# A change to a kernel

A Trainium2 kernel in Tile. Each change is traced through the code before it is run; then its result is given, and at the end why.

## The reference

~~~python
import jax, jax.numpy as jnp
from jax import lax
import numpy as np
D_MODEL = 1024
BATCH = 1
SEQ = 4096
DEPTH = 1
DEC_BATCH = 8
DEC_SEQ = 16
PAST_LEN = 1024
CHUNK = 64
MIX_WIDTH = D_MODEL
POOL_WINDOWS = (2, 4, 8, 16)
POOL_GROUP_DIM = D_MODEL // 16
POOL_WIDTH = len(POOL_WINDOWS) * POOL_GROUP_DIM
POOL_HIST = max(POOL_WINDOWS) - 1
CONV_WIDTH = 3 * D_MODEL // 8
CONV_K = 3
CONV_HIST = CONV_K - 1
GMLP_WIDTH = 3 * D_MODEL // 8
GMLP_HEADS = 6
GMLP_HEAD_DIM = GMLP_WIDTH // GMLP_HEADS
GMLP_CHUNK = 128
SPLIT_SIZES = (POOL_WIDTH, POOL_WIDTH,
               CONV_WIDTH, CONV_WIDTH, CONV_WIDTH, CONV_WIDTH,
               GMLP_WIDTH, GMLP_WIDTH, GMLP_WIDTH)
PROJ_WIDTH = sum(SPLIT_SIZES)
EPS = 1e-6
kernel_name = "hybrid_pool_conv_gmlp_stream_step"
def rmsnorm(x, g):
    x32 = x.astype(jnp.float32)
    y = x32 * lax.rsqrt(jnp.mean(x32 * x32, axis=-1, keepdims=True) + EPS)
    return (y * g.astype(jnp.float32)).astype(x.dtype)
def layernorm(x, g, b):
    x32 = x.astype(jnp.float32)
    mu = jnp.mean(x32, axis=-1, keepdims=True)
    var = jnp.mean(jnp.square(x32 - mu), axis=-1, keepdims=True)
    y = (x32 - mu) * lax.rsqrt(var + EPS)
    return (y * g.astype(jnp.float32) + b.astype(jnp.float32)).astype(x.dtype)
def pool_mix(p, hist, pos0, w_pool, pool_scale):
    L = p.shape[1]
    full = jnp.concatenate([hist, p], axis=1)
    cs = jnp.cumsum(full.astype(jnp.float32), axis=1)
    cs = jnp.pad(cs, ((0, 0), (1, 0), (0, 0)))
    pos = pos0 + jnp.arange(L, dtype=jnp.int32)
    outs = []
    for g, w in enumerate(POOL_WINDOWS):
        sl = slice(g * POOL_GROUP_DIM, (g + 1) * POOL_GROUP_DIM)
        wsum = cs[:, POOL_HIST + 1:, sl] - cs[:, POOL_HIST + 1 - w:POOL_HIST + 1 - w + L, sl]
        cnt = jnp.minimum(pos + 1, w).astype(jnp.float32)
        d = (wsum / cnt[None, :, None]).astype(p.dtype) - p[..., sl]
        outs.append(jnp.einsum('bld,de->ble', d, w_pool[g]))
    out = jnp.concatenate(outs, axis=-1) * pool_scale
    return out, full[:, -POOL_HIST:]
def conv_mix(q, hist, w_conv):
    L = q.shape[1]
    full = jnp.concatenate([hist, q], axis=1)
    out = sum(w_conv[k] * full[:, k:k + L] for k in range(CONV_K))
    return out, full[:, -CONV_HIST:]
def gmlp_mix(u, v, w_s, b_s):
    B, L, _ = v.shape
    n = min(L, GMLP_CHUNK)
    blk = jnp.arange(n) // CHUNK
    mask = blk[None, :] <= blk[:, None]
    w = jnp.where(mask[None], w_s[:, :n, :n], 0)
    vh = v.reshape(B, L // n, n, GMLP_HEADS, GMLP_HEAD_DIM)
    mixed = jnp.einsum('hts,bcshd->bcthd', w, vh) + b_s[:, :n].T[None, None, :, :, None]
    return u * mixed.reshape(B, L, GMLP_WIDTH)
def layer(x, c, pool_hist, conv_hist, pos0, norm_g, w_ada, b_ada, w_in, w_pool, pool_scale,
          w_conv, v_norm_g, v_norm_b, w_s, b_s, w_out):
    mod = jax.nn.silu(c) @ w_ada + b_ada
    shift, scale, gate = jnp.split(mod, 3, axis=-1)
    h = rmsnorm(x, norm_g) * (1 + scale[:, None]) + shift[:, None]
    z = h @ w_in
    p, z_pool, gb, gc, hx, z_conv, u, v, z_gmlp = jnp.split(
        z, list(np.cumsum(SPLIT_SIZES)[:-1]), axis=-1)
    y_pool, new_pool = pool_mix(p, pool_hist, pos0, w_pool, pool_scale)
    y_conv, new_conv = conv_mix(gc * hx, conv_hist, w_conv)
    vn = layernorm(v, v_norm_g, v_norm_b)
    y_gmlp = gmlp_mix(u, vn, w_s, b_s)
    y = jnp.concatenate([y_pool * jax.nn.silu(z_pool),
                         gb * y_conv * jax.nn.silu(z_conv),
                         y_gmlp * jax.nn.silu(z_gmlp)], axis=-1) @ w_out
    return x + gate[:, None] * y, new_pool, new_conv, vn
def setup_inputs(seed: int = 0) -> dict:
    key = jax.random.key(seed)
    ks = jax.random.split(key, 20)
    nrm = lambda k, s, sc: jax.random.normal(k, s, jnp.float32) * sc
    D = D_MODEL
    return {
        "x_prompt": nrm(ks[0], (BATCH, SEQ, D), 1.0),
        "x_sample": nrm(ks[1], (DEC_BATCH, DEC_SEQ, D), 1.0),
        "state_pool": nrm(ks[2], (DEPTH, DEC_BATCH, POOL_HIST, POOL_WIDTH), 1.0),
        "state_conv": nrm(ks[3], (DEPTH, DEC_BATCH, CONV_HIST, CONV_WIDTH), 1.0),
        "c_prompt": nrm(ks[4], (BATCH, D), 1.0),
        "c_sample": nrm(ks[5], (DEC_BATCH, D), 1.0),
        "norm_g": 1.0 + nrm(ks[6], (DEPTH, D), 0.05),
        "w_ada": nrm(ks[7], (DEPTH, D, 3 * D), 0.5 * D ** -0.5),
        "b_ada": nrm(ks[8], (DEPTH, 3 * D), 0.02),
        "w_in": nrm(ks[9], (DEPTH, D, PROJ_WIDTH), D ** -0.5),
        "w_pool": nrm(ks[10], (DEPTH, len(POOL_WINDOWS), POOL_GROUP_DIM, POOL_GROUP_DIM), POOL_GROUP_DIM ** -0.5),
        "pool_scale": 1.0 + nrm(ks[11], (DEPTH, POOL_WIDTH), 0.1),
        "w_conv": nrm(ks[12], (DEPTH, CONV_K, CONV_WIDTH), CONV_K ** -0.5),
        "v_norm_g": 1.0 + nrm(ks[13], (DEPTH, GMLP_WIDTH), 0.05),
        "v_norm_b": nrm(ks[14], (DEPTH, GMLP_WIDTH), 0.02),
        "w_s": nrm(ks[15], (DEPTH, GMLP_HEADS, GMLP_CHUNK, GMLP_CHUNK), GMLP_CHUNK ** -0.5),
        "b_s": 1.0 + nrm(ks[16], (DEPTH, GMLP_HEADS, GMLP_CHUNK), 0.1),
        "w_out": nrm(ks[17], (DEPTH, MIX_WIDTH, D), MIX_WIDTH ** -0.5),
        "final_norm_g": 1.0 + nrm(ks[18], (D,), 0.05),
    }
def reference(x_prompt, x_sample, state_pool, state_conv, c_prompt, c_sample, norm_g, w_ada, b_ada,
              w_in, w_pool, pool_scale, w_conv, v_norm_g, v_norm_b, w_s, b_s, w_out, final_norm_g):
    xp, xs = x_prompt, x_sample
    zero_pool = jnp.zeros((xp.shape[0], POOL_HIST, POOL_WIDTH), xp.dtype)
    zero_conv = jnp.zeros((xp.shape[0], CONV_HIST, CONV_WIDTH), xp.dtype)
    pool_p, conv_p, pool_s, conv_s, v_s = [], [], [], [], []
    for l in range(DEPTH):
        params = (norm_g[l], w_ada[l], b_ada[l], w_in[l], w_pool[l], pool_scale[l], w_conv[l],
                  v_norm_g[l], v_norm_b[l], w_s[l], b_s[l], w_out[l])
        xp, npool, nconv, _ = layer(xp, c_prompt, zero_pool, zero_conv, 0, *params)
        pool_p.append(npool)
        conv_p.append(nconv)
        xs, npool, nconv, vrows = layer(xs, c_sample, state_pool[l], state_conv[l], PAST_LEN, *params)
        pool_s.append(npool)
        conv_s.append(nconv)
        v_s.append(vrows)
    y_prompt = rmsnorm(xp, final_norm_g)
    y_sample = rmsnorm(xs, final_norm_g)
    return (y_prompt, y_sample, jnp.stack(pool_p), jnp.stack(conv_p), jnp.stack(pool_s),
            jnp.stack(conv_s), jnp.stack(v_s))
_drawn_inputs = setup_inputs
def setup_inputs(seed=0):
    import zlib
    import numpy as np
    out = dict(_drawn_inputs(seed))
    spreads = {}
    factors = {'state_pool': 3.742, 'pool_scale': 6.36, 'v_norm_b': 2.963, 'b_s': 4.077}
    for name, (base, spread) in spreads.items():
        noise = np.random.default_rng([zlib.crc32(name.encode()), seed]).standard_normal(out[name].shape)
        drawn = base * np.exp(spread * noise) if base else spread * noise
        out[name] = __import__('jax').numpy.asarray(drawn.astype(out[name].dtype))
    for name, factor in factors.items():
        out[name] = (out[name] * factor).astype(out[name].dtype)
    return out
~~~

## The kernel

This version passes the check below.

~~~python
from contextlib import ExitStack
import numpy as np
import concourse.bass as bass
import concourse.tile as tile
from concourse import bass_isa, mybir
from concourse._compat import with_exitstack
from concourse.masks import make_identity
F32 = mybir.dt.float32
F16 = mybir.dt.float16
BF16 = mybir.dt.bfloat16
I32 = mybir.dt.int32
AF = mybir.ActivationFunctionType
ALU = mybir.AluOpType
AX = mybir.AxisListType
RED = bass_isa.ReduceOp
P = 128
D = 1024
KT = D // P
SEQ = 4096
NB = 8
ND = 16
TB = 2
BT = TB * P
NPB = SEQ // BT
EPS = 1e-6
WINDOWS = (2, 4, 8, 16)
HIST = 15
MAGIC = 0x5F3759DF
PARTS = ((0, 0), (0, 1), (1, 0))
COLS = dict(p=0, zp=256, gb=512, gc=896, hx=1280, zc=1664, u=2048, v=2432, zg=2816)
class Blk:
    def __init__(self, i):
        self.i = i
        self.dec = i == NPB
        self.n = P if self.dec else BT
        self.tt = self.n // P
        self.last = i == NPB - 1
@with_exitstack
def trunk_kernel(ctx, tc, x, xs, xT, xsT, cT, wada, bada, badag, ng, win, wout, wpool, pscale, wconv,
                 lng, lnb, lngr, lnbr, wsT, wsS, bsr, bsS, fg, stp, stc, csel, cexp, ccnt, cinv,
                 y, ys, npp, ncp, nps, ncs, nvs):
    nc = tc.nc
    gsd = nc.dram_tensor("gate_s", (P, D), F32, kind="Internal").ap()
    pool = lambda name, bufs, **kw: ctx.enter_context(tc.tile_pool(name=name, bufs=bufs, **kw))
    wts = pool("wts", 1)
    con = pool("con", 1)
    hlp = pool("hlp", 2)
    yfp = pool("yfp", 1)
    xp = pool("xp", 4)
    tp = pool("tp", 2)
    sm = pool("sm", 3)
    psp = pool("psp", 8, space=bass.MemoryType.PSUM)
    def psum(name):
        return psp.tile([P, 512], F32, tag="ps", name=name)
    def pow2(m, inv, s):
        a = sm.tile([P, 1], F32, tag="p2a", name="p2a")
        nc.vector.tensor_scalar(a, m, 1e-30, None, ALU.max)
        b = sm.tile([P, 1], I32, tag="p2b", name="p2b")
        nc.vector.tensor_scalar(b, a.bitcast(I32), 0x7F800000, None, ALU.bitwise_and)
        nc.vector.tensor_scalar(inv, b.bitcast(F32), 2.0 ** -14, None, ALU.mult)
        nc.vector.reciprocal(s, inv)
    def rsqrt(v, n):
        def new(name):
            return temp(name, n) if n > 8 else sm.tile([P, n], F32, tag=name, name=name)
        t = new("rs_t").bitcast(I32)
        nc.vector.tensor_scalar(t, v.bitcast(I32), 1, None, ALU.logical_shift_right)
        r = new("rs_r")
        nc.vector.tensor_scalar(r.bitcast(I32), t, -1, MAGIC, ALU.mult, ALU.add)
        for _ in range(3):
            q = new("rs_q")
            nc.vector.tensor_tensor(q, r, r, ALU.mult)
            nc.vector.tensor_tensor(q, q, v, ALU.mult)
            nc.vector.tensor_scalar(q, q, -0.5, 1.5, ALU.mult, ALU.add)
            r2 = new("rs_r")
            nc.vector.tensor_tensor(r2, r, q, ALU.mult)
            r = r2
        return r
    def allmax(m, name):
        o = sm.tile([P, 1], F32, tag="am_" + name, name="am_" + name)
        nc.gpsimd.partition_all_reduce(o, m, P, RED.max)
        return o
    def split(dst_hi, dst_lo, src, s, pool=False):
        if pool:
            nc.gpsimd.tensor_scalar(dst_hi, src, s, 1.0, ALU.mult, ALU.mult)
        else:
            nc.scalar.activation(dst_hi, src, AF.Identity, scale=s)
        nc.vector.scalar_tensor_tensor(dst_lo, src, s, dst_hi, ALU.mult, ALU.subtract)
    def bound(out, src, junk):
        nc.scalar.activation(junk.bitcast(BF16), src, AF.Abs, accum_out=out)
    def absmax(out, src, axis=AX.X):
        nc.vector.tensor_reduce(out, src, axis, ALU.max, apply_absolute_value=True)
    def temp(name, n, dtype=F32):
        return tp.tile([P, BT], dtype, tag="tt", name=name, bufs=9)[:, :n]
    def wide(name):
        return tp.tile([P, 2 * BT], F32, tag="xk", name=name, bufs=3)
    def seg(ap, f=ND):
        return ap.rearrange("p (s f) -> p s f", f=f)
    ident = con.tile([P, P], F32, name="ident")
    make_identity(nc, ident)
    def load(ap, shape, name):
        t = con.tile(shape, F32, name=name)
        nc.sync.dma_start(t, ap)
        return t
    c_sb = load(cT, [P, KT, 32], "c_sb")
    sel = load(csel, [P, NB + 1], "sel")
    ba = load(bada, [P, 24], "ba")
    g_in = load(ng, [P, KT], "g_in")
    def xrows(k, t):
        return xs if k.dec else x[(k.i * TB + t) * P:(k.i * TB + t + 1) * P, :]
    def load_stats(k):
        ss = sm.tile([P, k.tt], F32, tag="ss", name="ss")
        for t in range(k.tt):
            xt = xp.tile([P, D], F32, tag="x", name="xt")
            nc.sync.dma_start(xt, xrows(k, t))
            nc.scalar.activation(xt, xt, AF.Square, accum_out=ss[:, t:t + 1])
        v = sm.tile([P, k.tt], F32, tag="msq", name="msq")
        nc.vector.tensor_scalar(v, ss, 1.0 / D, EPS, ALU.mult, ALU.add)
        return rsqrt(v, k.tt)
    blocks = [Blk(i) for i in range(NPB + 1)]
    order = [(g, j) for j in range(2) for g in ("gc", "hx", "gb", "zc")] + [("v", 0), ("p", 0), ("p", 1)]
    order += [(g, 2) for g in ("gc", "hx", "gb", "zc")] + [("zp", 0), ("zp", 1)]
    order += [(g, j) for j in range(3) for g in ("u", "zg")]
    width = lambda f: 3 if f[0] == "v" else 1
    slot = {f: sum(map(width, order[:i])) for i, f in enumerate(order)}
    NW, AHEAD = 25, 8
    wall = wts.tile([P, NW + 8, 2 * KT * P], F16, name="wall")
    def parts(at, n):
        return wall[:, at:at + n, :].rearrange("p n c -> p (n c)").rearrange("p (a k c) -> p a k c", a=2, k=KT)
    def raw(at, n=1):
        return wall[:, at:at + n, :].rearrange("p n c -> p (n c)").bitcast(F32).rearrange("p (k c) -> p k c", k=KT)
    def w_load(f):
        for i in range(width(f)):
            nc.sync.dma_start(raw(slot[f] + i + AHEAD), win[COLS[f[0]] // P + f[1] + i])
    nc.scalar.activation(c_sb, c_sb, AF.Silu)
    nc.vector.tensor_scalar(ba[:, 8:16], ba[:, 8:16], 1.0, None, ALU.add)
    def ada_load(ch):
        st = raw(NW + 4 * (ch % 2), 4)
        for q in range(2):
            nc.sync.dma_start(st[:, 4 * q:4 * q + 4, :], wada[ch, :, 4 * q:4 * q + 4, :])
        return st
    def ada_chunk(st):
        ps = psum("ps_ada")
        for k in range(KT):
            j = 32 * (k % 4)
            nc.tensor.matmul(ps[j:j + 32, :], c_sb[:, k, :], st[:, k, :], start=k < 4, stop=k >= 4,
                             tile_position=(0, j))
        t = wide("t_ada")
        nc.scalar.copy(t, ps)
        return t
    Am = con.tile([P, KT, NB + 1], F32, name="Am")
    Bm = con.tile([P, KT, NB + 1], F32, name="Bm")
    ih = con.tile([P, 1], F32, name="ih")
    sh = con.tile([P, 1], F32, name="sh")
    def hprep(b, r):
        n = b.n
        ps = psum("ps_r")
        for t in range(b.tt):
            nc.tensor.transpose(ps[:, t * P:(t + 1) * P], r[:, t:t + 1].broadcast_to([P, P]), ident)
        h = hlp.tile([P, 2, KT, BT], F16, tag="hl", name="h")
        for k2 in range(KT // 2):
            xk = wide("xk")[:, :2 * n].rearrange("p (a b) -> p a b", a=2)
            nc.sync.dma_start(xk, xsT[:, 2 * k2:2 * k2 + 2, :] if b.dec else xT[b.i, :, 2 * k2:2 * k2 + 2, :])
            for e in range(2):
                k = 2 * k2 + e
                t = temp("ht", n)
                hi, lo = h[:, 0, k, :n], h[:, 1, k, :n]
                if not b.dec:
                    A, B = Am[:, k, NB:NB + 1], Bm[:, k, NB:NB + 1]
                    nc.vector.scalar_tensor_tensor(t, xk[:, e, :], A, ps[:, :n], ALU.mult, ALU.mult)
                    nc.scalar.activation(hi, t, AF.Identity, bias=B)
                    nc.vector.scalar_tensor_tensor(lo, t, B, hi, ALU.add, ALU.subtract)
                else:
                    sh3 = [P, NB, ND]
                    A = Am[:, k, 0:NB].unsqueeze(2).broadcast_to(sh3)
                    B = Bm[:, k, 0:NB].unsqueeze(2).broadcast_to(sh3)
                    nc.vector.tensor_tensor(seg(t), seg(xk[:, e, :]), A, ALU.mult)
                    nc.vector.tensor_tensor(t, t, ps[:, :n], ALU.mult)
                    nc.vector.tensor_tensor(seg(t), seg(t), B, ALU.add)
                    nc.scalar.copy(hi, t)
                    nc.vector.tensor_tensor(lo, t, hi, ALU.subtract)
        return h
    def normalise0(x0):
        ones = wide("ones")[:, :P]
        nc.vector.memset(ones, 1.0)
        ps = psum("ps_r")[:, :BT]
        for q in range(2):
            sq = xp.tile([P, 4, BT], F32, tag="x", name="sq")
            nc.scalar.activation(sq, x0[:, 4 * q:4 * q + 4, :], AF.Square)
            for k in range(4):
                nc.tensor.matmul(ps, ones, sq[:, k, :], start=q == 0 and k == 0, stop=q == 1 and k == 3)
        v = temp("msq", BT)
        nc.vector.tensor_scalar(v, ps, 1.0 / D, EPS, ALU.mult, ALU.add)
        r = rsqrt(v, BT)
        nc.vector.tensor_tensor(x0, x0, r.unsqueeze(1).broadcast_to([P, KT, BT]), ALU.mult)
    def hprep0(x0):
        h = hlp.tile([P, 2, KT, BT], F16, tag="hl", name="h")
        for k in range(KT):
            t = x0[:, k, :]
            nc.vector.tensor_scalar(t, t, Am[:, k, NB:NB + 1], Bm[:, k, NB:NB + 1], ALU.mult, ALU.add)
            nc.scalar.copy(h[:, 0, k, :], t)
            (nc.gpsimd if k % 2 else nc.vector).tensor_tensor(h[:, 1, k, :], t, h[:, 0, k, :], ALU.subtract)
        return h
    w_hl, w_inv = {}, {}
    def prep_w(f):
        n = width(f)
        m = sm.tile([P, 3], F32, tag="wm", name="wm")
        w = parts(slot[f], n)
        sts = []
        for i in range(n):
            st = raw(slot[f] + i + AHEAD)
            cols = slice(i * P, (i + 1) * P)
            bound(m[:, i:i + 1], st, w[:, 0, :, cols])
            sts.append((st, cols))
        m1 = m[:, 0:1]
        if n > 1:
            m1 = sm.tile([P, 1], F32, tag="wm1", name="wm1")
            nc.vector.tensor_reduce(m1, m[:, 0:n], AX.X, ALU.max)
        inv = con.tile([P, 1], F32, name=f"winv_{f[0]}{f[1]}")
        s = sm.tile([P, 1], F32, tag="ws", name="ws")
        pow2(allmax(m1, "w"), inv, s)
        for i, (st, cols) in enumerate(sts):
            split(w[:, 0, :, cols], w[:, 1, :, cols], st, s, pool=(slot[f] + i) % 4 > 0)
        w_hl[f], w_inv[f] = w, inv
    def prep_next():
        if len(w_hl) < len(order):
            prep_w(order[len(w_hl)])
    def small_weights():
        g = {}
        g["wpool"] = load(wpool, [P, 2, P], "wpool_sb")
        g["pscale"] = load(pscale, [P, 2], "pscale_sb")
        g["wconv"] = load(wconv, [P, 3, 3], "wconv_sb")
        g["stc"] = load(stc, [P, 3, NB, 2], "stc_sb")
        g["cinv"] = load(cinv, [P, 2], "cinv_sb")
        g["ccnt"] = load(ccnt, [P, 2, ND], "ccnt_sb")
        lg = load(lng, [P, 6], "lng_sb")
        lb = load(lnb, [P, 6], "lnb_sb")
        g["qh"] = con.tile([P, 3, 2], F32, name="qh")
        g["ph"] = con.tile([P, 2, HIST], F32, name="ph")
        nc.vector.memset(g["qh"], 0.0)
        nc.vector.memset(g["ph"], 0.0)
        g["lg"], g["lb"] = lg, lb
        return g
    def mixer(g, dec):
        st = xp.tile([P, 6, P], F32, tag="x", name="st_ws")
        nc.sync.dma_start(st, wsS if dec else wsT)
        if not dec:
            nc.vector.memset(st[64:128, :, 0:64], 0.0)
        m = sm.tile([P, 1], F32, tag="wsm", name="wsm")
        absmax(m, st, AX.XY)
        inv = sm.tile([P, 1], F32, tag="wsi", name="wsi")
        s = sm.tile([P, 1], F32, tag="wss", name="wss")
        pow2(allmax(m, "ws"), inv, s)
        w = con.tile([P, 2, 6, P], F16, tag="ws", name="ws")
        split(w[:, 0], w[:, 1], st, s)
        gc = con.tile([P, 6], F32, tag="wsg", name="wsg")
        nc.vector.tensor_scalar(gc, g["lg"], inv, 2.0 ** -10, ALU.mult, ALU.mult)
        bias = con.tile([P, 6, P], F32, tag="wsb", name="wsb")
        nc.sync.dma_start(bias, (bsS if dec else bsr).broadcast_to([P, 6, P]))
        ones = wide("ones")[:, :P]
        nc.vector.memset(ones, 1.0)
        for i in range(2):
            ps = psum("ps_rs")
            nc.tensor.matmul(ps[:, 0:384], ones, st[:, 3 * i:3 * i + 3, :], start=True, stop=True)
            for j in range(3):
                e = 3 * i + j
                nc.vector.scalar_tensor_tensor(bias[:, e, :], ps[:, j * P:(j + 1) * P], g["lb"][:, e:e + 1],
                                               bias[:, e, :], ALU.mult, ALU.add)
        return w, gc, bias
    def gates(hf, st, g):
        t = ada_chunk(st)
        hs = slice(hf * 512, hf * 512 + 512)
        ex = wide("ex")[:, :2 * P].rearrange("p (a b) -> p a b", a=2)
        nc.sync.dma_start(ex, cexp)
        for i in range(2):
            gt = g["gp"][:, hs] if i == 0 else wide("gate_s")
            nc.sync.dma_start(gt, badag[:, hs].broadcast_to([P, 512]))
            ps = psum("ps_gate")
            nc.tensor.matmul(ps, ex[:, i, :], t, start=True, stop=True)
            nc.vector.tensor_tensor(gt, ps, gt, ALU.add)
            if i:
                nc.scalar.dma_start(gsd[:, hs], gt)
    def out_weights(hf, g):
        m = sm.tile([P, 4], F32, tag="wom", name="wom")
        w = parts(NW + 4 * hf, 4)
        sts = []
        for q in range(4):
            st = xp.tile([P, 2, 512], F32, tag="x", name="st_wo")
            nc.sync.dma_start(st, wout[hf, :, 2 * q:2 * q + 2, :])
            bound(m[:, q:q + 1], st, w[:, 0, 2 * q:2 * q + 2, :])
            sts.append(st)
        m1 = sm.tile([P, 1], F32, tag="wm1", name="wm1")
        nc.vector.tensor_reduce(m1, m, AX.X, ALU.max)
        inv = con.tile([P, 1], F32, name=f"woinv{hf}")
        s = sm.tile([P, 1], F32, tag="ws", name="ws")
        pow2(allmax(m1, "w"), inv, s)
        for q in range(4):
            split(w[:, 0, 2 * q:2 * q + 2, :], w[:, 1, 2 * q:2 * q + 2, :], sts[q], s)
        g["w"].append(w)
        g["inv"].append(inv)
    def use(b, f):
        if b.i == 0:
            while len(w_hl) < min(order.index(f) + 3, len(order)):
                prep_next()
            nc.vector.tensor_tensor(w_inv[f], w_inv[f], ih, ALU.mult)
        return w_hl[f]
    def proj(b, f, h):
        n = b.n
        w = use(b, f)
        ps = psum(f"z_{f[0]}")[:, :n]
        i = 0
        for k in range(KT):
            for a, c in PARTS:
                nc.tensor.matmul(ps, w[:, a, k, :], h[:, c, k, :n], start=i == 0, stop=i == 3 * KT - 1)
                i += 1
        return ps
    state = {}
    def finish(k, a, s, ya, ym):
        n = a.shape[1]
        nc.vector.tensor_tensor(ya[:, k, :n], a, s, ALU.mult)
        absmax(ym[:, k:k + 1], ya[:, k, :n])
    def conv_tile(b, j, h, ya, ym):
        G = state["G"]
        n = b.n
        wc = G["wconv"]
        ps = proj(b, ("gc", j), h)
        gc = temp("gc", n)
        nc.scalar.activation(gc, ps, AF.Identity, scale=w_inv[("gc", j)])
        ps = proj(b, ("hx", j), h)
        ci = w_inv[("hx", j)]
        q = tp.tile([P, BT + 2], F32, tag="q", name="q", bufs=2)
        c = temp("c", n)
        if not b.dec:
            q, cv, gv, pv = q[:, :n + 2], c, gc, ps
            at = lambda i: q[:, i:i + n]
            hist = q[:, 0:2]
            nc.gpsimd.tensor_copy(hist, G["qh"][:, j, :])
        else:
            q = q[:, :NB * (ND + 2)].rearrange("p (s f) -> p s f", f=ND + 2)
            cv, gv, pv = seg(c), seg(gc), seg(ps)
            at = lambda i: q[:, :, i:i + ND]
            nc.gpsimd.tensor_copy(q[:, :, 0:2], G["stc"][:, j])
        nc.vector.scalar_tensor_tensor(at(2), pv, ci, gv, ALU.mult, ALU.mult)
        if b.dec:
            nc.scalar.dma_start(ncs[:, j], q[:, :, ND:])
        else:
            nc.gpsimd.tensor_copy(G["qh"][:, j, :], q[:, n:n + 2])
        nc.scalar.activation(cv, at(2), AF.Identity, scale=wc[:, j, 2:3])
        for i in (1, 0):
            nc.vector.scalar_tensor_tensor(cv, at(i), wc[:, j, i:i + 1], cv, ALU.mult, ALU.add)
        ps = proj(b, ("gb", j), h)
        nc.vector.scalar_tensor_tensor(c, ps, w_inv[("gb", j)], c, ALU.mult, ALU.mult)
        ps = proj(b, ("zc", j), h)
        s = temp("sz", n)
        nc.scalar.activation(s, ps, AF.Silu, scale=w_inv[("zc", j)])
        finish(2 + j, c, s, ya, ym)
    def pool_in(b, i, h):
        G = state["G"]
        n = b.n
        ps = proj(b, ("p", i), h)
        wi = w_inv[("p", i)]
        d = temp("d", n)
        def ext(name):
            t = tp.tile([P, BT + 16], F32, tag="pw", name=name, bufs=5)
            return t[:, :n + 16] if not b.dec else t[:, :NB * 32].rearrange("p (s f) -> p s f", f=32)
        pe = ext("pe")
        cut = (lambda t, a, z=None: t[:, a:z]) if not b.dec else (lambda t, a, z=None: t[:, :, a:z])
        if not b.dec:
            nc.gpsimd.tensor_copy(pe[:, 1:16], G["ph"][:, i, :])
            nc.scalar.activation(pe[:, 16:], ps, AF.Identity, scale=wi)
            nc.gpsimd.tensor_copy(G["ph"][:, i, :], pe[:, n + 1:])
            dv = d
        else:
            nc.sync.dma_start(pe[:, :, 1:16], stp[:, i])
            nc.scalar.activation(pe[:, :, 16:], seg(ps), AF.Identity, scale=wi)
            nc.scalar.dma_start(nps[:, i], pe[:, :, 17:])
            dv = seg(d)
        depth = (2, 4)[i]
        sums, lo = [pe], 1
        for e in range(depth):
            w = 1 << e
            lo += w
            s = ext("pw")
            nc.gpsimd.tensor_tensor(cut(s, lo), cut(sums[-1], lo), cut(sums[-1], lo - w, -w), ALU.add)
            sums.append(s)
        for e, rows in ((depth - 1, slice(0, 64)), (depth, slice(64, 128))):
            s = sums[e]
            nc.vector.scalar_tensor_tensor(dv[rows], cut(s, 16)[rows], G["cinv"][rows, i:i + 1],
                                           cut(pe, 16)[rows], ALU.mult, ALU.subtract)
            if b.i == 0:
                f = sm.tile([P, ND], F32, tag="cf", name="cf")
                nc.vector.tensor_tensor(f[rows], s[rows, 16:32], G["ccnt"][rows, i, :], ALU.mult)
                nc.vector.tensor_tensor(d[rows, 0:ND], f[rows], pe[rows, 16:32], ALU.subtract)
        return d
    def pool_out(b, i, d, h, ya, ym):
        G = state["G"]
        n = b.n
        psd = psum("ps_pl")[:, :n]
        nc.tensor.matmul(psd, G["wpool"][:, i, :], d, start=True, stop=True)
        ps = proj(b, ("zp", i), h)
        s = temp("sz", n)
        nc.scalar.activation(s, ps, AF.Silu, scale=w_inv[("zp", i)])
        nc.vector.scalar_tensor_tensor(ya[:, i, :n], psd, G["pscale"][:, i:i + 1], s, ALU.mult, ALU.mult)
        absmax(ym[:, i:i + 1], ya[:, i, :n])
    def gmlp_v(b, h):
        f = ("v", 0)
        w, c = use(b, f), w_inv[f]
        vh = tp.tile([P, 2, 6, b.tt, 64], F16, tag="vh", name="vh", bufs=1)
        st = sm.tile([P, TB, 6], F32, tag="bst", name="bst")
        mv = sm.tile([P, TB, 2], F32, tag="bmv", name="bmv")
        pss = []
        for t in range(b.tt):
            ps = psum("z_v")[:, :384]
            i = 0
            for k in range(KT):
                for a, e in PARTS:
                    nc.tensor.matmul(ps, h[:, a, k, t * P:(t + 1) * P], w[:, e, k, :], start=i == 0, stop=i == 3 * KT - 1)
                    i += 1
            nc.vector.bn_stats(st[:, t, :], ps)
            nc.vector.bn_aggr(mv[:, t, :], st[:, t, :])
            pss.append(ps)
        tt = b.tt
        var = sm.tile([P, tt], F32, tag="var", name="var")
        nc.vector.tensor_scalar(var, mv[:, :tt, 1], c, c, ALU.mult, ALU.mult)
        nc.vector.tensor_scalar(var, var, EPS, None, ALU.add)
        r = rsqrt(var, tt)
        a = sm.tile([P, tt], F32, tag="va", name="va")
        nb = sm.tile([P, tt], F32, tag="vb", name="vb")
        nc.vector.tensor_scalar(a, r, c, 2.0 ** 10, ALU.mult, ALU.mult)
        nc.vector.tensor_tensor(nb, mv[:, :tt, 0], a, ALU.mult)
        nc.vector.tensor_scalar(nb, nb, -1.0, None, ALU.mult)
        for t in range(tt):
            v = tp.tile([P, 384], F32, tag="v32", name="v32", bufs=2)
            nc.vector.tensor_scalar(v, pss[t], a[:, t:t + 1], nb[:, t:t + 1], ALU.mult, ALU.add)
            v3 = seg(v, 64)
            nc.scalar.copy(vh[:, 0, :, t, :], v3)
            nc.vector.tensor_tensor(vh[:, 1, :, t, :], v3, vh[:, 0, :, t, :], ALU.subtract)
            if b.dec:
                gb = xp.tile([P, 2, 384], F32, tag="x", name="gb_ln")
                nc.sync.dma_start(gb[:, 0, :], lngr.broadcast_to([P, 384]))
                nc.sync.dma_start(gb[:, 1, :], lnbr.broadcast_to([P, 384]))
                vn = tp.tile([P, 384], F32, tag="v32", name="vn", bufs=2)
                nc.vector.scalar_tensor_tensor(vn, v, 2.0 ** -10, gb[:, 0, :], ALU.mult, ALU.mult)
                nc.vector.tensor_tensor(vn, vn, gb[:, 1, :], ALU.add)
                nc.scalar.dma_start(nvs, vn)
        return vh
    def gmlp_mix(b, i, vh):
        G = state["G"]
        ps = psum("ps_mix")
        m = temp("mix", b.n)
        w, gc, bias = G["mixer"]
        for e in range(2):
            hd = 2 * i + e
            o = ps[:, e * P:(e + 1) * P]
            for n, (a, c) in enumerate(PARTS):
                st = vh[:, a, hd, :, :] if not b.dec else vh[:, a, 2 * i:2 * i + 2, 0, :]
                nc.tensor.matmul(o, st, w[:, c, hd, :], start=n == 0, stop=n == 2)
            to = slice(64 * e, 64 * e + 64)
            for t in range(b.tt):
                of = to if b.dec else slice(64 * t, 64 * t + 64)
                nc.vector.scalar_tensor_tensor(m[to, t * P:(t + 1) * P], o[of], gc[of, hd:hd + 1],
                                               bias[of, hd, :], ALU.mult, ALU.add)
        return m
    def gmlp_out(b, i, m, h, ya, ym):
        n = b.n
        ps = proj(b, ("u", i), h)
        nc.vector.scalar_tensor_tensor(m, ps, w_inv[("u", i)], m, ALU.mult, ALU.mult)
        ps = proj(b, ("zg", i), h)
        s = temp("sz", n)
        nc.scalar.activation(s, ps, AF.Silu, scale=w_inv[("zg", i)])
        finish(5 + i, m, s, ya, ym)
    def in_block(b, h):
        ya = yfp.tile([P, KT, BT], F32, tag="y", name="ya")
        ym = sm.tile([P, KT], F32, tag="ym", name="ym")
        if b.i == 0:
            state["G"] = small_weights()
            state["O"] = O = {"w": [], "inv": [], "gp": con.tile([P, D], F32, name="gate_p")}
            O["fg"] = con.tile([P, D], F32, name="fgain")
        conv_tile(b, 0, h, ya, ym)
        conv_tile(b, 1, h, ya, ym)
        if b.i == 1:
            gates(0, ada_st.pop(0), state["O"])
            out_weights(0, state["O"])
        vh = gmlp_v(b, h)
        if b.i == 0:
            state["G"]["mixer"] = mixer(state["G"], False)
        if b.dec:
            state["G"]["mixer"] = mixer(state["G"], True)
        ds = [pool_in(b, i, h) for i in range(2)]
        conv_tile(b, 2, h, ya, ym)
        if b.i == 1:
            gates(1, ada_st.pop(0), state["O"])
            out_weights(1, state["O"])
        for i in range(2):
            pool_out(b, i, ds[i], h, ya, ym)
        if b.i == 0:
            nc.sync.dma_start(O["fg"], fg.broadcast_to([P, D]))
            state["h"] = hprep(blocks[1], load_stats(blocks[1]))
        for i in range(3):
            m = gmlp_mix(b, i, vh)
            gmlp_out(b, i, m, h, ya, ym)
        if b.last:
            nc.scalar.dma_start(npp, state["G"]["ph"])
            nc.scalar.dma_start(ncp, state["G"]["qh"])
        m1 = sm.tile([P, 1], F32, tag="ym1", name="ym1")
        nc.vector.tensor_reduce(m1, ym, AX.X, ALU.max)
        iy = sm.tile([P, 1], F32, tag="iy", name="iy")
        sy = sm.tile([P, 1], F32, tag="sy", name="sy")
        pow2(allmax(m1, "y"), iy, sy)
        return ya, iy, sy
    def split_y(b, ya, sy):
        yh = hlp.tile([P, 2, KT, BT], F16, tag="hl", name="yh")
        for k in range(KT):
            split(yh[:, 0, k, :b.n], yh[:, 1, k, :b.n], ya[:, k, :b.n], sy)
        return yh
    def out_block(b, yh, iy):
        O = state["O"]
        io = sm.tile([P, 2], F32, tag="io", name="io")
        for hf in range(2):
            nc.vector.tensor_tensor(io[:, hf:hf + 1], iy, O["inv"][hf], ALU.mult)
        gate = O["gp"]
        if b.dec:
            gate = xp.tile([P, D], F32, tag="x", name="gate_s")
            nc.sync.dma_start(gate, gsd)
        for t in range(b.tt):
            xt = xp.tile([P, D], F32, tag="x", name="xr")
            nc.sync.dma_start(xt, xrows(b, t))
            for hf in range(2):
                ps = psum("ps_o")
                w = O["w"][hf]
                i = 0
                for k in range(KT):
                    for a, c in PARTS:
                        nc.tensor.matmul(ps, yh[:, a, k, t * P:(t + 1) * P], w[:, c, k, :], start=i == 0, stop=i == 3 * KT - 1)
                        i += 1
                hs = slice(hf * 512, hf * 512 + 512)
                nc.vector.scalar_tensor_tensor(ps, ps, io[:, hf:hf + 1], gate[:, hs], ALU.mult, ALU.mult)
                nc.vector.tensor_tensor(xt[:, hs], ps, xt[:, hs], ALU.add)
            ss = sm.tile([P, 1], F32, tag="oss", name="oss")
            junk = wide("junk")
            nc.scalar.activation(junk.bitcast(BF16), xt, AF.Square, accum_out=ss)
            v = sm.tile([P, 1], F32, tag="omsq", name="omsq")
            nc.vector.tensor_scalar(v, ss, 1.0 / D, EPS, ALU.mult, ALU.add)
            r = rsqrt(v, 1)
            nc.vector.scalar_tensor_tensor(xt, xt, r, O["fg"], ALU.mult, ALU.mult)
            nc.scalar.dma_start(ys if b.dec else y[(b.i * TB + t) * P:(b.i * TB + t + 1) * P, :], xt)
    chunks = (2, 3, 0, 1)
    ada_st = [ada_load(2)]
    x0 = yfp.tile([P, KT, BT], F32, tag="y", name="x0")
    nc.sync.dma_start(x0, xT[0])
    ada_st += [ada_load(3)]
    normalise0(x0)
    for n, ch in enumerate(chunks):
        t = ada_chunk(ada_st.pop(0))
        if n < 2:
            w_load(order[n])
            ada_st.append(ada_load(chunks[n + 2]))
            prep_next()
        ps = psum("ps_mod")
        pv = ps[:, 0:64].rearrange("p (a b) -> p a b", a=4)[:, :, 0:NB + 1]
        for i in range(4):
            nc.tensor.matmul(pv[:, i, :], t[:, i * P:(i + 1) * P], sel, start=True, stop=True)
        half = ch % 2
        bias = ba[:, ch * 4:ch * 4 + 4].unsqueeze(2).broadcast_to([P, 4, NB + 1])
        dst = (Am if ch >= 2 else Bm)[:, half * 4:half * 4 + 4, :]
        nc.vector.tensor_tensor(dst, pv, bias, ALU.add)
        if ch >= 2:
            gv = g_in[:, half * 4:half * 4 + 4].unsqueeze(2).broadcast_to([P, 4, NB + 1])
            nc.vector.tensor_tensor(dst, dst, gv, ALU.mult)
    for f in order[2:]:
        w_load(f)
    bd = wide("bd")[:, :2 * KT * (NB + 1)].rearrange("p (a b c) -> p a b c", a=2, b=KT)
    for e, M in enumerate((Am, Bm)):
        nc.vector.scalar_tensor_tensor(bd[:, e], M, -1.0, M, ALU.mult, ALU.max)
    nc.vector.scalar_tensor_tensor(bd[:, 0], bd[:, 0], 32.0, bd[:, 1], ALU.mult, ALU.add)
    hm = sm.tile([P, 1], F32, tag="hm", name="hm")
    nc.vector.tensor_reduce(hm, bd[:, 0], AX.XY, ALU.max)
    pow2(allmax(hm, "h"), ih, sh)
    nc.vector.tensor_scalar(Am, Am, sh, None, ALU.mult)
    nc.vector.tensor_scalar(Bm, Bm, sh, None, ALU.mult)
    h = hprep0(x0)
    prev = None
    for b in blocks:
        ya, iy, sy = in_block(b, h)
        if b.i == 0:
            h = state["h"]
            ada_st += [ada_load(4), ada_load(5)]
        elif not b.dec:
            nb = blocks[b.i + 1]
            h = hprep(nb, load_stats(nb))
        if prev is not None:
            out_block(*prev)
        yh = split_y(b, ya, sy)
        prev = (b, yh, iy)
    out_block(*prev)
def kernel(x_prompt, x_sample, state_pool, state_conv, c_prompt, c_sample, norm_g, w_ada, b_ada,
           w_in, w_pool, pool_scale, w_conv, v_norm_g, v_norm_b, w_s, b_s, w_out, final_norm_g):
    import concourse.bacc as _bacc
    import concourse.tile as _tile
    from concourse import mybir as _mybir
    from concourse.bass_utils import run_bass_kernel_spmd as _run
    f = np.asarray
    cont = np.ascontiguousarray
    xp, xs = f(x_prompt)[0], f(x_sample).reshape(NB * ND, D)
    cc = np.concatenate([f(c_sample), f(c_prompt), np.zeros((32 - NB - 1, D), np.float32)], axis=0)
    col = lambda a, n: cont(f(a).reshape(n, P).T)
    ws = f(w_s)[0]
    wsS = np.zeros((P, 6, P), np.float32)
    for s in range(NB):
        sl = slice(s * ND, s * ND + ND)
        wsS[sl, :, sl] = ws[:, :ND, :ND].transpose(2, 0, 1)
    wp = f(w_pool)[0]
    wpb = np.zeros((P, 2, P), np.float32)
    for gi in range(4):
        sl = slice((gi % 2) * 64, (gi % 2) * 64 + 64)
        wpb[sl, gi // 2, sl] = wp[gi]
    bs = f(b_s)[0]
    twice = lambda a: cont(np.concatenate([f(a).reshape(6, 64).T] * 2, axis=0))
    csel = np.zeros((P, NB + 1), np.float32)
    cexp = np.zeros((P, 2, P), np.float32)
    for j in range(4):
        csel[32 * j + np.arange(NB + 1), np.arange(NB + 1)] = 1.0
        cexp[32 * j + NB, 0, :] = 1.0
        cexp[32 * j + np.arange(P) // ND, 1, np.arange(P)] = 1.0
    win_of = np.array([[WINDOWS[2 * i + p // 64] for i in range(2)] for p in range(P)])
    cinv = (1.0 / win_of).astype(np.float32)
    ccnt = (1.0 / np.minimum(np.arange(ND)[None, None, :] + 1, win_of[:, :, None])).astype(np.float32)
    ins = dict(
        x=xp, xs=xs,
        xT=cont(xp.reshape(NPB, BT, KT, P).transpose(0, 3, 2, 1)),
        xsT=cont(xs.reshape(P, KT, P).transpose(2, 1, 0)),
        cT=cont(cc.reshape(32, KT, P).transpose(2, 1, 0)),
        wada=cont(f(w_ada)[0].reshape(KT, P, 6, 512).transpose(2, 1, 0, 3)),
        bada=col(b_ada, 24),
        badag=f(b_ada)[:, 2 * D:],
        ng=col(norm_g, KT),
        win=cont(f(w_in)[0].reshape(KT, P, 25, P).transpose(2, 1, 0, 3)),
        wout=cont(f(w_out)[0].reshape(KT, P, 2, 512).transpose(2, 1, 0, 3)),
        wpool=wpb,
        pscale=col(pool_scale, 2),
        wconv=cont(f(w_conv)[0].reshape(3, 3, P).transpose(2, 1, 0)),
        lng=twice(v_norm_g),
        lnb=twice(v_norm_b),
        lngr=f(v_norm_g),
        lnbr=f(v_norm_b),
        wsT=cont(ws.transpose(2, 0, 1)),
        wsS=wsS,
        bsr=bs.reshape(1, 6, P),
        bsS=np.tile(bs[:, :ND], (1, NB)).reshape(1, 6, P),
        fg=f(final_norm_g).reshape(1, D),
        stp=cont(f(state_pool)[0].reshape(NB, HIST, 2, P).transpose(3, 2, 0, 1)),
        stc=cont(f(state_conv)[0].reshape(NB, 2, 3, P).transpose(3, 2, 0, 1)),
        csel=csel, cexp=cexp, ccnt=ccnt, cinv=cinv,
    )
    outs = dict(y=(SEQ, D), ys=(P, D), npp=(P, 2, HIST), ncp=(P, 3, 2), nps=(P, 2, NB, HIST),
                ncs=(P, 3, NB, 2), nvs=(P, 384))
    nc = _bacc.Bacc("TRN2", target_bir_lowering=False, num_devices=1, dynamic_dma_scratch_size=1024)
    arrays, args = {}, []
    for name, a in ins.items():
        a = cont(a)
        arrays[f"in_{name}"] = a
        args.append(nc.dram_tensor(f"in_{name}", a.shape, _mybir.dt.from_np(a.dtype), kind="ExternalInput").ap())
    for name, shape in outs.items():
        args.append(nc.dram_tensor(f"out_{name}", shape, F32, kind="ExternalOutput").ap())
    with _tile.TileContext(nc) as tc:
        trunk_kernel(tc, *args)
    r = _run(nc, [arrays], core_ids=[0])
    got = {name: r.results[0][f"out_{name}"] for name in outs}
    y_prompt = got["y"][None]
    y_sample = got["ys"].reshape(NB, ND, D)
    npool_p = got["npp"].transpose(2, 1, 0).reshape(1, 1, HIST, 256)
    nconv_p = got["ncp"].transpose(2, 1, 0).reshape(1, 1, 2, 384)
    npool_s = got["nps"].transpose(2, 3, 1, 0).reshape(1, NB, HIST, 256)
    nconv_s = got["ncs"].transpose(2, 3, 1, 0).reshape(1, NB, 2, 384)
    nv_s = got["nvs"].reshape(1, NB, ND, 384)
    return tuple(cont(a) for a in (y_prompt, y_sample, npool_p, nconv_p, npool_s, nconv_s, nv_s))
~~~

## The check

Each version is built for the chip and then run in the instruction-level simulator with its race detector on. The run must end, and the outputs must be finite and agree with the reference within bounds. A version can fail by a data race, a semaphore race, a deadlock, NaN or inf, wrong values, a read of memory that it has not written, or a refusal by the build. The simulator fills memory that was never written with NaN and refuses most reads of bytes that still belong to an earlier tile. Tile gives a tile its slot at its first write; tiles of one tag take their slots in the order in which the code first writes them, while other ready work may be reordered; a deadlock over slots is found when the kernel is built.

## Change 1, to the kernel above

~~~diff
--- before.py
+++ after.py
@@ -53,9 +53,10 @@
     def psum(name):
         return psp.tile([P, 512], F32, tag="ps", name=name)
     def pow2(m, inv, s):
-        a = sm.tile([P, 1], F32, tag="p2a", name="p2a")
+        n = m.shape[1]
+        a = sm.tile([P, 4], F32, tag="p2a", name="p2a")[:, :n]
         nc.vector.tensor_scalar(a, m, 1e-30, None, ALU.max)
-        b = sm.tile([P, 1], I32, tag="p2b", name="p2b")
+        b = sm.tile([P, 4], I32, tag="p2b", name="p2b")[:, :n]
         nc.vector.tensor_scalar(b, a.bitcast(I32), 0x7F800000, None, ALU.bitwise_and)
         nc.vector.tensor_scalar(inv, b.bitcast(F32), 2.0 ** -14, None, ALU.mult)
         nc.vector.reciprocal(s, inv)
@@ -76,7 +77,7 @@
             r = r2
         return r
     def allmax(m, name):
-        o = sm.tile([P, 1], F32, tag="am_" + name, name="am_" + name)
+        o = sm.tile([P, 4], F32, tag="am_" + name, name="am_" + name)[:, :m.shape[1]]
         nc.gpsimd.partition_all_reduce(o, m, P, RED.max)
         return o
     def split(dst_hi, dst_lo, src, s, pool=False):
@@ -85,8 +86,9 @@
         else:
             nc.scalar.activation(dst_hi, src, AF.Identity, scale=s)
         nc.vector.scalar_tensor_tensor(dst_lo, src, s, dst_hi, ALU.mult, ALU.subtract)
-    def bound(out, src, junk):
-        nc.scalar.activation(junk.bitcast(BF16), src, AF.Abs, accum_out=out)
+    def bound(out, src):
+        junk = wide("junk").bitcast(BF16).rearrange("p (a b) -> p a b", a=src.shape[1])
+        nc.scalar.activation(junk, src, AF.Abs, accum_out=out)
     def absmax(out, src, axis=AX.X):
         nc.vector.tensor_reduce(out, src, axis, ALU.max, apply_absolute_value=True)
     def temp(name, n, dtype=F32):
@@ -97,14 +99,14 @@
         return ap.rearrange("p (s f) -> p s f", f=f)
     ident = con.tile([P, P], F32, name="ident")
     make_identity(nc, ident)
-    def load(ap, shape, name):
+    def load(ap, shape, name, queue=None):
         t = con.tile(shape, F32, name=name)
-        nc.sync.dma_start(t, ap)
+        (queue or nc.sync).dma_start(t, ap)
         return t
-    c_sb = load(cT, [P, KT, 32], "c_sb")
-    sel = load(csel, [P, NB + 1], "sel")
-    ba = load(bada, [P, 24], "ba")
-    g_in = load(ng, [P, KT], "g_in")
+    c_sb = load(cT, [P, KT, 32], "c_sb", nc.scalar)
+    sel = load(csel, [P, NB + 1], "sel", nc.scalar)
+    ba = load(bada, [P, 24], "ba", nc.scalar)
+    g_in = load(ng, [P, KT], "g_in", nc.scalar)
     def xrows(k, t):
         return xs if k.dec else x[(k.i * TB + t) * P:(k.i * TB + t + 1) * P, :]
     def load_stats(k):
@@ -123,6 +125,7 @@
     width = lambda f: 3 if f[0] == "v" else 1
     slot = {f: sum(map(width, order[:i])) for i, f in enumerate(order)}
     NW, AHEAD = 25, 8
+    LA, SC = 4, 4
     wall = wts.tile([P, NW + 8, 2 * KT * P], F16, name="wall")
     def parts(at, n):
         return wall[:, at:at + n, :].rearrange("p n c -> p (n c)").rearrange("p (a k c) -> p a k c", a=2, k=KT)
@@ -201,29 +204,38 @@
             (nc.gpsimd if k % 2 else nc.vector).tensor_tensor(h[:, 1, k, :], t, h[:, 0, k, :], ALU.subtract)
         return h
     w_hl, w_inv = {}, {}
-    def prep_w(f):
-        n = width(f)
-        m = sm.tile([P, 3], F32, tag="wm", name="wm")
-        w = parts(slot[f], n)
-        sts = []
-        for i in range(n):
-            st = raw(slot[f] + i + AHEAD)
-            cols = slice(i * P, (i + 1) * P)
-            bound(m[:, i:i + 1], st, w[:, 0, :, cols])
-            sts.append((st, cols))
-        m1 = m[:, 0:1]
-        if n > 1:
+    groups = [order[0:2], order[2:4], order[4:8], order[8:9], order[9:13], order[13:17], order[17:21], order[21:23]]
+    scaled = {}
+    def scale_group():
+        fs = groups[len(scaled)]
+        n = len(fs)
+        m = sm.tile([P, 4], F32, tag="wm", name="wm")
+        for i, f in enumerate(fs):
+            for e in range(width(f)):
+                bound(m[:, i + e:i + e + 1], raw(slot[f] + e + AHEAD))
+        if fs[0][0] == "v":
             m1 = sm.tile([P, 1], F32, tag="wm1", name="wm1")
-            nc.vector.tensor_reduce(m1, m[:, 0:n], AX.X, ALU.max)
-        inv = con.tile([P, 1], F32, name=f"winv_{f[0]}{f[1]}")
-        s = sm.tile([P, 1], F32, tag="ws", name="ws")
-        pow2(allmax(m1, "w"), inv, s)
-        for i, (st, cols) in enumerate(sts):
-            split(w[:, 0, :, cols], w[:, 1, :, cols], st, s, pool=(slot[f] + i) % 4 > 0)
-        w_hl[f], w_inv[f] = w, inv
-    def prep_next():
-        if len(w_hl) < len(order):
-            prep_w(order[len(w_hl)])
+            nc.vector.tensor_reduce(m1, m[:, 0:3], AX.X, ALU.max)
+            m = m1
+        inv = con.tile([P, n], F32, name=f"winv{len(scaled)}")
+        s = con.tile([P, n], F32, name=f"wsc{len(scaled)}")
+        pow2(allmax(m[:, 0:n], "w"), inv, s)
+        scaled[len(scaled)] = (fs, inv, s)
+    def split_next():
+        f = order[len(w_hl)]
+        fs, inv, s = next(g for g in scaled.values() if f in g[0])
+        i = fs.index(f)
+        w = parts(slot[f], width(f))
+        for e in range(width(f)):
+            cols = slice(e * P, (e + 1) * P)
+            split(w[:, 0, :, cols], w[:, 1, :, cols], raw(slot[f] + e + AHEAD), s[:, i:i + 1],
+                  pool=(slot[f] + e) % 4 > 0)
+        w_hl[f], w_inv[f] = w, inv[:, i:i + 1]
+    def prep_to(n):
+        while len(w_hl) < min(n, len(order)):
+            while sum(len(g[0]) for g in scaled.values()) < min(len(w_hl) + 1 + SC, len(order)):
+                scale_group()
+            split_next()
     def small_weights():
         g = {}
         g["wpool"] = load(wpool, [P, 2, P], "wpool_sb")
@@ -286,7 +298,7 @@
         for q in range(4):
             st = xp.tile([P, 2, 512], F32, tag="x", name="st_wo")
             nc.sync.dma_start(st, wout[hf, :, 2 * q:2 * q + 2, :])
-            bound(m[:, q:q + 1], st, w[:, 0, 2 * q:2 * q + 2, :])
+            bound(m[:, q:q + 1], st)
             sts.append(st)
         m1 = sm.tile([P, 1], F32, tag="wm1", name="wm1")
         nc.vector.tensor_reduce(m1, m, AX.X, ALU.max)
@@ -299,9 +311,10 @@
         g["inv"].append(inv)
     def use(b, f):
         if b.i == 0:
-            while len(w_hl) < min(order.index(f) + 3, len(order)):
-                prep_next()
-            nc.vector.tensor_tensor(w_inv[f], w_inv[f], ih, ALU.mult)
+            prep_to(order.index(f) + 1 + LA)
+            for fs, inv, _ in scaled.values():
+                if fs[0] == f:
+                    nc.vector.tensor_scalar(inv, inv, ih, None, ALU.mult)
         return w_hl[f]
     def proj(b, f, h):
         n = b.n
@@ -552,9 +565,7 @@
     for n, ch in enumerate(chunks):
         t = ada_chunk(ada_st.pop(0))
         if n < 2:
-            w_load(order[n])
             ada_st.append(ada_load(chunks[n + 2]))
-            prep_next()
         ps = psum("ps_mod")
         pv = ps[:, 0:64].rearrange("p (a b) -> p a b", a=4)[:, :, 0:NB + 1]
         for i in range(4):
@@ -566,8 +577,9 @@
         if ch >= 2:
             gv = g_in[:, half * 4:half * 4 + 4].unsqueeze(2).broadcast_to([P, 4, NB + 1])
             nc.vector.tensor_tensor(dst, dst, gv, ALU.mult)
-    for f in order[2:]:
+    for f in order:
         w_load(f)
+    prep_to(2)
     bd = wide("bd")[:, :2 * KT * (NB + 1)].rearrange("p (a b c) -> p a b c", a=2, b=KT)
     for e, M in enumerate((Am, Bm)):
         nc.vector.scalar_tensor_tensor(bd[:, e], M, -1.0, M, ALU.mult, ALU.max)
~~~

### Trace

1. The diff, hunk by hunk.
- `pow2`: `p2a` and `p2b` become [P,4] tiles cut to `m.shape[1]` columns.
- `allmax`: the output is a [P,4] tile cut to the width of `m`.
- `bound`: the junk output moves from the weight area to a `wide("junk")` tile, tag `xk`, 3 slots.
- `load`: an optional queue; `c_sb`, `sel`, `ba` and `g_in` load through `nc.scalar`.
- `LA, SC = 4, 4`; `prep_w` becomes `scale_group`, `split_next` and `prep_to`. Scales are per group, in `con`.
- `out_weights`: calls the new `bound`.
- `use`: prepares further ahead and multiplies the whole group's `inv` by `ih` once.
- Start-up: weight loads and preparation leave the ada loop; all `w_load` calls come after it, then `prep_to(2)`.

2. `pow2` and `allmax` shapes. For the single-column callers (`hm`, `m1`, the mixer's `m`), n = 1 and every operand is [P,1]. For a group of four, `m[:, 0:4]` gives `o` [P,4], `a` and `b` [P,4], and `inv` and `s` [P,4] from `con`. The element work is per column, and the partition maximum is per column too. `a.bitcast(I32)` now acts on a slice, like `temp(...)` slices in `rsqrt`; the last dimension keeps 4-byte elements. Only columns `:n` are written and only those are read.

3. `bound` shapes. A `wide` tile is [P,512] F32, which as BF16 is 1024 elements. For `raw(...)`, `src` is [P,8,128], so the view is [P,8,128]. For `st_wo` it is [P,2,512]. Both products are 1024, and output and input dims agree. The accumulator goes to an F32 column as before.

4. Can the junk tiles block the three `xk` slots? A junk tile has one writer and no reader, so it frees after its activation. The three-tile holder is `gates`: `t`, `ex` and `gate_s`. No `bound` stands between them; `out_weights` follows the whole of `gates`. `hprep`, `normalise0` and `mixer` call neither `use` nor `bound` while their wide tiles are live. At start-up, `prep_to(2)` makes eight junk tiles after the four `t_ada` tiles and before `bd`; they wait for weight loads and for the slots of earlier `xk` tiles. Those loads do not depend on `bd`. No cycle of slots appears.

5. Groups against `order`. `order` has 8 + 3 + 4 + 2 + 6 = 23 entries, and the slices 0:2, 2:4, 4:8, 8:9, 9:13, 13:17, 17:21, 21:23 cover it without gaps. Entry 8 is `("v", 0)`, alone. In its group i = 0 and e = 0..2, so columns 0..2 are written and `m[:, 0:3]` is reduced to `m1`. In other groups width is 1 and columns 0..n-1 are all written before `m[:, 0:n]` is read.

6. `prep_to` by hand. First call, n = 2: with `len(w_hl)` = 0 the target is min(5, 23); groups 0, 1 and 2 give 2, 4, 8, so three groups are scaled. Split of `gc0`; then the target is 6 and `hx0` splits. First `use` in block 0, index 0, asks for 5: at three splits the target is 8, at four it is 9, so the `v` group is scaled, then splitting continues. A middle trip, `use` of `v` (index 8), asks for 13 splits: at twelve the target is 17, met by group 5. The last uses cap at 23 for both loops, and the group sum reaches exactly 23, so `groups[len(scaled)]` never runs past 7. The entry being split is always in a scaled group, since scaled entries form a prefix longer than `len(w_hl)`.

7. Does a split overwrite raw data still needed? The raw copy of slot s lies at s + 8, and the split of slot s writes slot s. The raw data there belongs to slot s − 8, already scaled and split earlier in the code. `gc0` writes slot 0, empty. `v` writes slots 8, 9 and 10, which held the raw `gc0`, `hx0`, `gb0`; its own raw lies at 16, 17, 18. The last, slot 24, writes raw of slot 16. Scaling ahead only reads raw slots above those written, and the old junk write into the weight area is gone.

8. Weight loads against the ada stages. Chunks 2 and 0 use slots 25–28, chunks 3 and 1 use 29–32. Raw weights of slots 17–24 land there, but all `w_load` calls follow the last `ada_chunk` in the code, so the tracked write-after-read dependency orders them. `order[0]` and `order[1]` are still loaded, by `for f in order`. After block 0, `ada_load(4)` and `ada_load(5)` refill 25–32; by then the last `use` has capped the splits at 23, so each raw tile there has been read.

9. Is `ih` applied once, before each use? `proj` calls `use` before any scale is read, and call order in block 0 follows `order`: convolutions 0 and 1, `v`, `p0`, `p1`, convolution 2, `zp`, then `u` and `zg`. The first member of a group is therefore used before the others. `if fs[0] == f` matches one group, and each f reaches `use` once in block 0, so the product is made once. Later groups are multiplied at their own first member. The split scale `s` is a separate tile, taken by `reciprocal` before that product, so the splits get the unmodified scale. In `gmlp_v`, `use(b, f), w_inv[f]` evaluates left to right, so the entry exists. `ih` is written by `pow2(allmax(hm, "h"), ih, sh)` before block 0.

10. Lifetimes in `sm`. `wm`, `am_w`, `p2a` and `p2b` live only through one `pow2`. The long-lived `s` moved to `con` under distinct names `wsc0`..`wsc7`, with `winv0`..`winv7`; neither name collides with `ws`, `wsg` or `wsb`. Space: 23 small `con` tiles become 16, and [P,4] fits the same 32-byte padding as [P,1], so no growth.

11. Engines. DMAs from the scalar queue are hardware-generated by the Trainium skill's DMA page, and plain copies are allowed there. The pointer scalars `s[:, i:i+1]`, `inv[:, i:i+1]` and `ih` are F32 [P,1] columns in SBUF. The GpSimd split reads and writes SBUF only. No PSUM access changes.

12. Weighing. No fault was found. The riskiest new access is the shared `inv` of a group, multiplied in place before its later members are used; the separate `s` tile and the test `fs[0] == f` close it. The residual doubt is the multi-column `partition_all_reduce`, whose builder checks are not printed. The version is expected to pass.

Verdict before the run: it passes the check (chance of passing: 90 in 100).

### Result

The version passed the check.

## Why change 1 passed

A near version gave wrong values:

~~~text
output 0 (1, 4096, 1024): relative error 8.114e-02 (under 2e-2 is asked for); farthest at (0, 608, 426): -1.1386220455169678 for 0.9471916556358337
output 1 (8, 16, 1024): relative error 7.154e-02 (under 2e-2 is asked for); farthest at (4, 10, 600): -2.7278807163238525 for -1.5165174007415771
output 2 (1, 1, 15, 256): relative error 5.494e-07 (under 2e-2 is asked for); farthest at (0, 0, 10, 135): -2.302574872970581 for -2.30257248878479
output 3 (1, 1, 2, 384): relative error 6.023e-01 (under 2e-2 is asked for); farthest at (0, 0, 0, 150): -1.3881357908248901 for 3.9470651149749756
[cut]
~~~

From that version to this one:

~~~diff
--- before.py
+++ after.py
@@ -87,6 +87,7 @@
             nc.scalar.activation(dst_hi, src, AF.Identity, scale=s)
         nc.vector.scalar_tensor_tensor(dst_lo, src, s, dst_hi, ALU.mult, ALU.subtract)
-    def bound(out, src, junk):
-        nc.scalar.activation(junk.bitcast(BF16), src, AF.Abs, accum_out=out)
+    def bound(out, src):
+        junk = wide("junk").bitcast(BF16).rearrange("p (a b) -> p a b", a=src.shape[1])
+        nc.scalar.activation(junk, src, AF.Abs, accum_out=out)
     def absmax(out, src, axis=AX.X):
         nc.vector.tensor_reduce(out, src, axis, ALU.max, apply_absolute_value=True)
@@ -212,5 +213,5 @@
         for i, f in enumerate(fs):
             for e in range(width(f)):
-                bound(m[:, i + e:i + e + 1], raw(slot[f] + e + AHEAD), parts(slot[f], width(f))[:, 0, :, e * P:(e + 1) * P])
+                bound(m[:, i + e:i + e + 1], raw(slot[f] + e + AHEAD))
         if fs[0][0] == "v":
             m1 = sm.tile([P, 1], F32, tag="wm1", name="wm1")
@@ -298,5 +299,5 @@
             st = xp.tile([P, 2, 512], F32, tag="x", name="st_wo")
             nc.sync.dma_start(st, wout[hf, :, 2 * q:2 * q + 2, :])
-            bound(m[:, q:q + 1], st, w[:, 0, 2 * q:2 * q + 2, :])
+            bound(m[:, q:q + 1], st)
             sts.append(st)
         m1 = sm.tile([P, 1], F32, tag="wm1", name="wm1")
~~~

The change scales weights in whole groups, up to seven entries ahead of the one being split (`SC` is 4, rounded up to the end of a group), while raw tile s lies in wall slot s + 8 (`AHEAD`). Any write into a slot during scaling could therefore destroy a raw tile not yet split. `junk = wide("junk")` keeps `bound` out of the wall, so of the preparation steps only `split` writes there.

In the near version the junk went to `parts(slot[f], width(f))[:, 0, ...]`. With five entries split, the target is 10, so `order[9:13]` is scaled: slots 11, 12, 13, 14. Those held raw slots 3, 4, 5, 6. The first two were split; slots 5 and 6, `("hx", 1)` and `("gb", 1)`, were not, and k = 0 to 3 of each was overwritten. The other groups hit only raw tiles already split.

The message fits: output 3, the convolution state, errs by 0.6 with its farthest point at column 150, which is in j = 1. Output 2, the pool state, is right, and outputs 0 and 1 are off through the mixed result.

The rule comes from Tile's dependency tracking: accesses to the same bytes of one tile, at least one of them a write, keep the order in which the code writes them, so here a wrong written order gives wrong values, not a race. Before the change, `prep_w` bounded and split one entry at a time, so the junk hit only raw tiles already split.

On a chip. No chip run of this version is shown, and a pass in the simulator leaves that open.

The trace in hindsight. The forecast was right. Step 7 decided it: it lists what each split overwrites and notes that "the old junk write into the weight area is gone". It does not count what that write would have hit under scaling ahead: raw slots 5 and 6. Step 12 instead ranks the shared `inv` as riskiest; that was safe too, by the separate `s` and the test `fs[0] == f`. The pass settles the doubt in step 12 about the multi-column `partition_all_reduce`, whose builder checks were not printed, and the slot argument of step 4 for the junk tiles.

To carry over. When a preparation pass is moved several entries ahead of its consumer in a buffer where raw and finished data overlap at an offset, list every write of that pass, throwaway outputs included, and check by slot number whether the raw entry there has already been consumed.
